# A change to a kernel

A Trainium2 kernel in raw Bass. Each change is traced through the code before it is run; then its result is given, and at the end why.

## The inputs

From the reference program:

~~~python
D_MODEL = 1024
BATCH = 1
SEQ = 256
DEPTH = 2
N_EVEN = (DEPTH + 1) // 2
N_ODD = DEPTH // 2
D_A = D_MODEL // 2
D_B = D_MODEL // 2
CONV_A = 31
CONV_B = 3
D_IN_EVEN = 2 * D_A + 3 * D_B
D_RNN = D_MODEL
RNN_BLOCK = 256
RNN_HEADS = D_RNN // RNN_BLOCK
CONV_C = 4
LRU_C = 8.0
N_EXPERTS = 16
N_EXPERT_GROUPS = 4
EXPERTS_PER_GROUP = N_EXPERTS // N_EXPERT_GROUPS
TOP_K = 2
D_EXPERT = D_MODEL
MOE_BLOCK = 128
LN_EPS = 1e-5
ALPHA = (2.0 * DEPTH) ** 0.25
BETA = (8.0 * DEPTH) ** -0.25
HEAD_DIM = 64
A_HEADS = 4
IDX_HEADS = 8
IDX_DIM = 64
DSA_TOPK_MAX = 256
DSA_IDX_SCALE = (IDX_HEADS ** -0.5) * (IDX_DIM ** -0.5)
B_HEADS = 4
MOBA_BLOCK = 256
MOBA_TOPK = 3
MOBA_Q_CHUNK = 64
C_HEADS = 8
Q_BLOCK = 128
D_FF = 2816
ROPE_THETA = 10000.0
RMS_EPS = 1e-6
A_WIDTH = A_HEADS * HEAD_DIM
B_WIDTH = B_HEADS * HEAD_DIM
C_WIDTH = C_HEADS * HEAD_DIM
MIX_WIDTH = A_WIDTH + B_WIDTH + C_WIDTH
IN_WIDTH = sum(IN_SIZES)
_drawn_inputs = setup_inputs
def setup_inputs(seed=0):
    out = dict(first_inputs(seed))
    for name, value in second_inputs(seed + 1).items():
        if name != "x":
            out[name + "_2"] = value
    return out
def setup_inputs(seed=0):
    import zlib
    import numpy as np
    out = dict(_drawn_inputs(seed))
    spreads = {}
    factors = {'even_a_ln_g': 2.682,
     'even_a_ln_b': 2.754,
     'odd_b_gate_a': 7.209,
     'odd_b_gate_x': 6.414,
     'a_q_norm_2': 6.952,
     'a_k_norm_2': 7.623,
     'b_q_norm_2': 7.714,
     'b_k_norm_2': 7.604,
     'c_q_norm_2': 6.119,
     'c_k_norm_2': 6.311}
    for name, (base, spread) in spreads.items():
        noise = np.random.default_rng([zlib.crc32(name.encode()), seed]).standard_normal(out[name].shape)
        drawn = base * np.exp(spread * noise) if base else spread * noise
        out[name] = __import__('jax').numpy.asarray(drawn.astype(out[name].dtype))
    for name, factor in factors.items():
        out[name] = (out[name] * factor).astype(out[name].dtype)
    return out
~~~

## The kernel

This version passes the check below. Parts that the changes do not touch are left out, as marked.

~~~python
from contextlib import ExitStack
import concourse.bass as bass
from concourse import mybir
ALU = mybir.AluOpType
ACT = mybir.ActivationFunctionType
AX = mybir.AxisListType.X
F32 = mybir.dt.float32
F32R = mybir.dt.float32r
I32 = mybir.dt.int32
P = 128
SEQ = 256
TB = SEQ // P
D = 1024
KC = D // P
SLOT = 2048
RAW_SLOTS = 6
SPLIT_SLOTS = 3
AHEAD = 3
DEPTH = 2
# ... lines 20 to 29 left out
NE = 16
NG = 4
EPG = NE // NG
CAP = 64
ROUNDS = SEQ // CAP
MOE_CHUNKS = 12
D_FF = 2816
FF_COLS = 256
FF_GROUPS = D_FF // FF_COLS
# ... lines 39 to 57 left out
C_ODD_IN = C_MOE0 + NE * MOE_CHUNKS
C_GATES = C_ODD_IN + 2 * (2 * D // 512)
# ... lines 60 to 80 left out
class N:
    def __init__(self, base, *terms):
        self.base, self.terms = base, terms
    def __add__(self, n):
        return N(self.base + n, *self.terms)
    def __sub__(self, n):
        return self + (-n)
    def times(self, m):
        return N(self.base * m, *[(r, k * m) for r, k in self.terms])
    def plus(self, reg, k):
        return N(self.base, *self.terms, (reg, k))
    @property
    def v(self):
        out = self.base
        for r, k in self.terms:
            out = r * k + out
        return out
# ... lines 98 to 103 left out
def build_program(nc, A, out, stop=99):
    ctx = ExitStack()
    with ctx:
        base = (nc.sbuf_base + 63) // 64 * 64
        place = [base]
        def at(name, shape, dt=F32):
            cols = 1
            for s in shape[1:]:
                cols *= s
            t = nc.alloc_sbuf_tensor_at(name, shape, dt, offset=place[0])
            place[0] += (cols * 4 + 31) // 32 * 32
            assert place[0] <= nc.sbuf_usable_end, name
            return t
        def sem(name):
            return ctx.enter_context(nc.semaphore(name))
# ... lines 119 to 124 left out
        ident = at("ident", [P, P])
        tri = at("tri", [P, 2 * P])
        tri_strict = at("tri_strict", [P, P])
        slot_ids = at("slot_ids", [P, ROUNDS, P])
# ... lines 129 to 143 left out
        std = at("std", [P, TB])
        rstd = at("rstd", [P, TB])
        nmr = at("nmr", [P, TB])
        sp8 = at("sp8", [P, 8])
# ... lines 148 to 153 stand in the diff
        region1 = place[0]
        vrows = [at(f"vrows{i}", [P, P]) for i in range(len(VEC_SETS))]
        place[0] = region1
        u_even = at("u_even", [P, TB, EVEN_IN])
# ... lines 158 to 175 left out
        X_hi = at("X_hi", [P, TB, D], F32R)
        X_lo = at("X_lo", [P, TB, D], F32R)
        xe = at("xe", [P, KC, 2 * CAP], F32R)
        pick = at("pick", [P, TB, P], F32R)
        pickT = at("pickT", [P, SEQ], F32R)
        gslot = at("gslot", [P, 1])
        gb = at("gb", [CAP, 2, 512])
        ub = at("ub", [CAP, 2, 512])
        heT = at("heT", [P, KC, 2 * CAP], F32R)
        Y_hi = at("Y_hi", [P, D], F32R)
        Y_lo = at("Y_lo", [P, D], F32R)
# ... lines 187 to 191 left out
        rank = at("rank", [P, TB, NE])
        top2 = at("top2", [P, TB, NE])
        gscore = at("gscore", [P, TB, NG])
        grank = at("grank", [P, TB, NG])
        gcmp = at("gcmp", [P, TB, NG, NG])
        gcmp2 = at("gcmp2", [P, TB, NG, NG])
        chosen = at("chosen", [P, TB, NE])
# ... lines 199 to 205 stand in the diff
        place[0] = region
        xn = at("xn", [P, TB, D])
        sg = at("sg", [P, 2, 512])
        hb = at("hb", [P, 512])
# ... lines 210 to 215 left out
        QK = at("QK", [P, TB, 2560])
# ... lines 217 to 239 left out
        acc = ctx.enter_context(nc.psum_tensor("acc", [P, 4, 512], F32))
        W = ctx.enter_context(nc.psum_tensor("W", [P, 4, 512], F32))
        landed = [sem(f"landed{i}") for i in range(RAW_SLOTS)]
        hi_ready = sem("hi_ready")
        lo_ready = sem("lo_ready")
        used = sem("used")
        small_in = sem("small_in")
        consts = sem("consts")
        vec_ps = sem("vec_ps")
        vecs_ok = sem("vecs_ok")
        wr_ok = sem("wr_ok")
        xt_ps, xt_hi_s, xt_lo_s = sem("xt_ps"), sem("xt_hi_s"), sem("xt_lo_s")
        tm_act, tm_dve = sem("tm_act"), sem("tm_dve")
        ln_in = sem("ln_in")
        ln_mv, ln_std, ln_rs = sem("ln_mv"), sem("ln_std"), sem("ln_rs")
        ln_x1a, ln_x0, ln_x1 = sem("ln_x1a"), sem("ln_x0"), sem("ln_x1")
        x_ready = sem("x_ready")
        ev = {n: sem("ev_" + n) for n in ("pad", "sig", "a", "bx", "tp", "tr", "conv", "back", "mv", "std", "an", "an_ps", "silu", "done")}
        od = {n: sem("od_" + n) for n in ("pad", "tp", "tr", "xc", "hi", "lo", "gates", "ri", "nla", "exp", "m2", "sqrt", "h", "out_hi", "done", "sp", "sp2")}
        rt = {n: sem("rt_" + n) for n in ("xhi", "xlo", "logits", "max", "exp", "chosen", "ranks", "counts", "ready")}
        me = {n: sem("me_" + n) for n in ("pick", "ga", "xe", "pt", "pte", "gb", "g", "sg", "ub", "h", "tr", "hh", "hT", "yh", "y", "sc")}
        rm = {n: sem("rm_" + n) for n in ("ssa", "ssd", "std", "rs", "xa", "xd")}
# ... lines 262 to 268 stand in the diff
            return c.base % RAW_SLOTS
        def split_slot(c):
# ... lines 271 to 276 stand in the diff
            w = heads * HD
            src = proj[:, :, src_at:src_at + w].rearrange("p b (h d) -> p b h d", d=HD)
            dst = QK[:, :, dst_at:dst_at + w].rearrange("p b (h d) -> p b h d", d=HD)
            tmp = scratch[:, :, 0:w].rearrange("p b (h d) -> p b h d", d=HD)
            for b in range(TB):
                eng.tensor_tensor(dst[:, b], src[:, b], ropeC[:, b:b + 1, :].to_broadcast([P, heads, HD]), ALU.mult)
                for lo, hi in ((0, 32), (32, 0)):
# ... lines 284 to 292 stand in the diff
                if c.terms or c.base >= RAW_SLOTS:
                    sp.wait_ge(lo_ready, (c - (RAW_SLOTS - 1)).v)
                k, n = shape
                dst = raw[slot_of(c)][:, 0:k * n].rearrange("p (k n) -> p k n", k=k)
# ... lines 297 to 304 stand in the diff
                for k in range(KC):
                    load(c0 + k, rows(w, k * P, 1, 0, D), (1, D))
            def moe(layer, c0):
                with sp.Fori(0, NE) as e:
                    w1 = A["moe_w1"][layer, bass.ds(e, 1)].rearrange("a k n -> (a k) n")
                    w3 = A["moe_w3"][layer, bass.ds(e, 1)].rearrange("a k n -> (a k) n")
                    w2 = A["moe_w2"][layer, bass.ds(e, 1)].rearrange("a k n -> (a k) n")
                    c = N(c0).plus(e, MOE_CHUNKS)
                    i = 0
                    for n in range(2):
                        for w in (w1, w3):
                            for half in range(2):
                                load(c + i, rows(w, 512 * half, 4, 512 * n, 512), (4, 512))
                                i += 1
# ... lines 319 to 324 stand in the diff
                wd = A[f"ffn{which}_w_down_2"][bass.ds(l, 1)].rearrange("a k n -> (a k) n")
                def up(w, c, j):
                    src = w[:, bass.ds(j * FF_COLS, FF_COLS)].rearrange("(k p) n -> p k n", p=P)
                    load(c, src, (KC, FF_COLS))
                def down(c, j):
                    src = wd[bass.ds(j * FF_COLS, FF_COLS), :].rearrange("(k p) n -> p k n", p=P)
# ... lines 331 to 337 stand in the diff
                        up(wu, c + 1, i * 2 + (t + 1))
                        down(c + 2, i * 2 + t)
                down(c0 + (FF_CHUNKS - 1), FF_GROUPS - 1)
            projection(N(C_EVEN_IN), A["even_w_in"][0], EVEN_IN // 512, 512)
            out_projection(N(C_EVEN_OUT), A["even_w_out"][0])
# ... lines 343 to 349 stand in the diff
                out_projection(N(C_ODD_OUT), A["odd_w_out"][0])
            if stop >= 3:
                moe(1, C_MOE1)
            if stop >= 4:
                with sp.Fori(0, DEPTH) as l:
                    c0 = N(C_LAYERS).plus(l, LAYER_CHUNKS)
                    ffn(c0 + C_FFN1, l, 1)
                    w_in = A["w_in_2"][bass.ds(l, 1)].rearrange("a k n -> (a k) n")
                    w_out = A["w_out_2"][bass.ds(l, 1)].rearrange("a k n -> (a k) n")
                    projection(c0 + C_MIX_IN, w_in, IN_GROUPS, IN_COLS)
                    out_projection(c0 + C_MIX_OUT, w_out)
                    ffn(c0 + C_FFN2, l, 2)
                sp.wait_ge(x_ready, X_LAYERS + 3 * DEPTH)
            if stop < 4:
# ... lines 364 to 369 stand in the diff
        @block.gpsimd
        def _(pool):
            g = nc.gpsimd
            pool.dma_start(x[:], A["x"].rearrange("a (b p) d -> p (a b) d", p=P)).then_inc(small_in, 16)
            for i, names in enumerate(VEC_SETS):
                r = 0
                for name, n in names:
                    a = A[name]
                    dims = "abcd"[:len(a.shape)]
                    flat = a.rearrange(f"{' '.join(dims)} -> ({' '.join(dims)})")
# ... lines 380 to 382 left out
            pool.dma_start(wr[:], A["w_router"].rearrange("(k p) e -> p k e", p=P)).then_inc(small_in, 16)
            pool.dma_start(br[:], A["b_router"].partition_broadcast(P)).then_inc(small_in, 16)
            pool.dma_start(ropeC[:], A["rope_cos"].rearrange("(b p) d -> p b d", p=P)).then_inc(small_in, 16)
            pool.dma_start(ropeS[:], A["rope_sin"].rearrange("(b p) d -> p b d", p=P)).then_inc(small_in, 16)
            def load_ln(i):
                which, layer = 1 + i % 2, i // 2
                pool.dma_start(lng[:], A[f"ln{which}_g"][layer].partition_broadcast(P)).then_inc(ln_in, 16)
                pool.dma_start(lnb[:], A[f"ln{which}_b"][layer].partition_broadcast(P)).then_inc(ln_in, 16)
# ... lines 391 to 440 left out
        def _(act):
            s = nc.scalar
            def split(c, cols=SLOT):
                act.wait_ge(landed[slot_of(c)], landed_count(c).v)
                if c.terms or c.base >= SPLIT_SLOTS:
                    act.wait_ge(used, (c - (SPLIT_SLOTS - 1)).v)
                s.activation(w_hi[split_slot(c)][:, 0:cols], raw[slot_of(c)][:, 0:cols], ACT.Copy).then_inc(hi_ready, 1)
            def transposed(call, gain=None):
                for q in range(4):
                    act.wait_ge(xt_ps, (call.times(4) + (q + 1)).v)
                    if gain is None:
                        last = s.activation(xT_hi[:, 2 * q:2 * q + 2, :].rearrange("p a t -> p (a t)"), W[:, q, :], ACT.Copy)
                    else:
                        for kk in range(2):
                            last = s.activation(xT_hi[:, 2 * q + kk, :], W[:, q, kk * SEQ:(kk + 1) * SEQ], ACT.Copy,
                                                scale=gain(2 * q + kk))
                    last.then_inc(xt_hi_s, 1)
            def projection(c0, dst, groups, n):
                for j in range(groups):
                    split(c0 + (2 * j + AHEAD), n_after(c0 + (2 * j + AHEAD)))
                    act.wait_ge(used, (c0 + (2 * j + 2)).v)
                    s.activation(dst[:, 0, n * j:n * (j + 1)], W[:, (2 * j) % 4, 0:n], ACT.Copy).then_inc(tm_act, 1)
                    split(c0 + (2 * j + 1 + AHEAD), n_after(c0 + (2 * j + 1 + AHEAD)))
# ... lines 464 to 470 left out
            def layer_norm(i):
# ... lines 472 to 474 left out
                s.activation(x[:, 1, :], x[:, 1, :], ACT.Identity, bias=nmr[:, 1:2], scale=rstd[:, 1:2]).then_inc(ln_x1a, 1)
# ... lines 476 to 506 left out
            s.activation(xT_hi[:, 0:4, :], a2[:], ACT.Copy).then_inc(ev["silu"], 1)
# ... lines 508 to 516 left out
            def experts(layer, c0):
                i = layer
                transposed(N(1 + 2 * layer))
                s.activation(X_hi[:], x[:], ACT.Copy).then_inc(rt["xhi"], 1)
                act.wait_ge(rt["max"], i + 1)
                s.activation(prob[:], prob[:], ACT.Exp).then_inc(rt["exp"], 1)
                for half in range(2):
                    act.wait_ge(me["ga"], 34 * layer + half + 1)
                    s.activation(xe[:, 4 * half:4 * half + 4, :], W[:, 3, :], ACT.Copy).then_inc(me["xe"], 1)
                with act.Fori(0, NE) as e:
# ... lines 527 to 529 left out
                    def bottom(dst, bank, n, after, name):
                        act.wait_ge(used, (c + after).v)
                        s.activation(dst[:, n, :], W[CAP:P, bank, :], ACT.Copy).then_inc(me[name], 1)
                    def silu(n):
                        act.wait_ge(me["g"], (two + (n + 1)).v)
                        s.activation(gb[:, n, :], gb[:, n, :], ACT.Silu).then_inc(me["sg"], 1)
                    def hidden_hi(n):
                        act.wait_ge(me["tr"], (two + (n + 1)).v)
                        s.activation(heT[:, 4 * n:4 * n + 4, 0:CAP],
                                     W[:, 3, 256 * n:256 * n + 256].rearrange("p (k t) -> p k t", t=CAP),
                                     ACT.Copy).then_inc(me["hh"], 1)
# ... lines 541 to 545 left out
                    s.activation(gslot[:], W[:, 3, SEQ:SEQ + 1], ACT.Copy).then_inc(me["pte"], 1)
# ... lines 547 to 560 left out
                    hidden_hi(1)
                    split(c + 13)
                    for half in range(2):
                        act.wait_ge(me["ga"], (N(34 * layer + half + 3).plus(e, 2)).v)
                        s.activation(xe[:, 4 * half:4 * half + 4, :], W[:, 3, :], ACT.Copy).then_inc(me["xe"], 1)
                        if half == 0:
                            split(c + 14)
# ... lines 568 to 573 stand in the diff
            if stop >= 2:
                transposed(N(2))
                projection(N(C_ODD_IN), u_odd, 2 * D // 512, 512)
                act.wait_ge(od["pad"], 1)
                for i in range(8):
# ... lines 579 to 584 left out
                act.wait_ge(od["sp"], 1)
# ... lines 586 to 589 left out
                s.activation(xT_hi[:], xc[:], ACT.Copy).then_inc(od["hi"], 1)
# ... lines 591 to 602 left out
                s.activation(xT_hi[:], xc[:], ACT.Copy).then_inc(od["out_hi"], 1)
# ... lines 604 to 608 left out
            def rms(call):
# ... lines 610 to 613 left out
                s.activation(std[:], std[:], ACT.Sqrt, bias=rmeps[:], scale=1.0 / D).then_inc(rm["std"], 1)
                act.wait_ge(rm["rs"], (call + 1).v)
                s.activation(xn[:, 0, :], x[:, 0, :], ACT.Copy, scale=rstd[:, 0:1]).then_inc(rm["xa"], 1)
# ... lines 617 to 619 left out
            def ffn(c0, last):
                def silu(parity, consumed):
                    act.wait_ge(used, consumed.v)
                    s.activation(sg[:, parity, :], W[:, 2 * parity, :], ACT.Silu).then_inc(ff["sg"], 1)
# ... lines 624 to 642 left out
            def mixer(l, c0):
                lay = N(0, (l, 1))
                c = c0 + C_MIX_IN
                for j in range(IN_GROUPS):
                    split(c + (2 * j + 3), 4 * IN_COLS if 2 * j + 3 < 16 else D)
                    act.wait_ge(used, (c + (2 * j + 2)).v)
                    s.activation(proj[:, 0, IN_COLS * j:IN_COLS * (j + 1)], W[:, (2 * j) % 4, 0:IN_COLS],
                                 ACT.Copy).then_inc(tm_act, 1)
# ... lines 651 to 660 left out
                s.activation(hrs[:], hsum[:], ACT.Sqrt, bias=rmeps[:], scale=1.0 / HD).then_inc(mx["std"], 1)
# ... lines 662 to 668 left out
                s.activation(QK[:, :, 960:1024], QK[:, :, 896:960], ACT.Copy).then_inc(mx["dup"], 1)
                for i in range(0, 10, 2):
                    act.wait_ge(mx["qkt"], (lay.times(10) + (i + 1)).v)
# ... lines 672 to 709 left out
        def _(dve):
# ... lines 711 to 720 left out
            def transposed(call, gain=None):
                for q in range(4):
                    dve.wait_ge(xt_hi_s, (call.times(4) + (q + 1)).v)
                    hi = xT_hi[:, 2 * q:2 * q + 2, :].rearrange("p a t -> p (a t)").bitcast(F32)
                    lo = xT_lo[:, 2 * q:2 * q + 2, :].rearrange("p a t -> p (a t)")
                    if gain is None:
                        last = v.tensor_tensor(lo, W[:, q, :], hi, ALU.subtract)
                    else:
                        for kk in range(2):
                            cols = slice(kk * SEQ, (kk + 1) * SEQ)
# ... lines 731 to 733 left out
            def projection(c0, dst, groups, n):
                for j in range(groups):
                    rest(c0 + (2 * j + AHEAD), n_after(c0 + (2 * j + AHEAD)))
                    dve.wait_ge(used, (c0 + (2 * j + 2)).v)
                    v.tensor_copy(dst[:, 1, n * j:n * (j + 1)], W[:, (2 * j + 1) % 4, 0:n]).then_inc(tm_dve, 1)
                    rest(c0 + (2 * j + 1 + AHEAD), n_after(c0 + (2 * j + 1 + AHEAD)))
# ... lines 740 to 829 left out
            v.tensor_tensor(xT_lo[:, 0:4, :], a2[:], xT_hi[:, 0:4, :].bitcast(F32), ALU.subtract).then_inc(ev["done"], 1)
# ... lines 831 to 844 left out
            def experts(layer, c0):
                i = layer
                transposed(N(1 + 2 * layer))
                dve.wait_ge(rt["xhi"], i + 1)
                v.tensor_tensor(X_lo[:], x[:], X_hi[:].bitcast(F32), ALU.subtract).then_inc(rt["xlo"], 1)
                dve.wait_ge(rt["logits"], i + 1)
# ... lines 851 to 857 left out
                v.drain().then_inc(rt["max"], 1)
                dve.wait_ge(rt["exp"], i + 1)
# ... lines 860 to 878 left out
                v.drain().then_inc(rt["chosen"], 1)
# ... lines 880 to 886 left out
                dve.wait_ge(rt["ranks"], i + 1)
# ... lines 888 to 894 left out
                v.drain().then_inc(rt["ready"], 1)
                def pick_tokens(e):
                    for b in range(TB):
                        last = v.tensor_scalar(pick[:, b, :], slot_ids[:, 0, :], pos[:, b, e], None, ALU.is_equal)
                    last.then_inc(me["pick"], 1)
                pick_tokens(slice(0, 1))
                with dve.Fori(0, NE) as e:
# ... lines 902 to 907 left out
                    def hidden(bank, n):
# ... lines 909 to 911 left out
                        v.tensor_tensor(ub[:, n, :], ub[:, n, :], gb[:, n, :], ALU.mult).then_inc(me["h"], 1)
                    def hidden_lo(n):
                        dve.wait_ge(me["hh"], (two + (n + 1)).v)
                        v.tensor_tensor(heT[:, 4 * n:4 * n + 4, CAP:2 * CAP],
                                        W[:, 3, 256 * n:256 * n + 256].rearrange("p (k t) -> p k t", t=CAP),
                                        heT[:, 4 * n:4 * n + 4, 0:CAP].bitcast(F32), ALU.subtract).then_inc(me["hT"], 1)
                    rest(c + 3)
                    rest(c + 4)
                    add_bottom(gb, 0, 0, "gb").then_inc(me["g"], 1)
# ... lines 921 to 925 left out
                    add_bottom(gb, 2, 1, "gb").then_inc(me["g"], 1)
# ... lines 927 to 931 left out
                    pick_tokens(bass.ds(e + 1, 1))
                    rest(c + 11)
                    rest(c + 12)
                    hidden_lo(1)
                    rest(c + 13)
                    rest(c + 14)
# ... lines 938 to 943 stand in the diff
            if stop >= 2:
                v.memset(xrT[:, :, 0:CONV_C - 1], 0.0).then_inc(od["pad"], 1)
                v.scalar_tensor_tensor(spt[:, 0, :], vecs[:, VEC_AT["odd_lam"]:VEC_AT["odd_lam"] + 8], -1.0,
                                       vecs[:, VEC_AT["odd_lam"]:VEC_AT["odd_lam"] + 8], ALU.mult, ALU.max).then_inc(od["sp"], 1)
                transposed(N(2))
                projection(N(C_ODD_IN), u_odd, 2 * D // 512, 512)
# ... lines 950 to 959 left out
                dve.sem_inc(od["xc"], 1)
# ... lines 961 to 977 left out
                dve.wait_ge(od["hi"], 1)
                v.tensor_tensor(xT_lo[:], xc[:], xT_hi[:].bitcast(F32), ALU.subtract).then_inc(od["lo"], 1)
# ... lines 980 to 989 left out
                v.scalar_tensor_tensor(lru_t[:].rearrange("p a t -> p (a t)"), xc[:].rearrange("p a t -> p (a t)"), 1.0,
                                       lru_t[:].rearrange("p a t -> p (a t)"), ALU.add, ALU.mult).then_inc(od["m2"], 1)
# ... lines 992 to 999 left out
                dve.wait_ge(od["out_hi"], 1)
                v.tensor_tensor(xT_lo[:], xc[:], xT_hi[:].bitcast(F32), ALU.subtract).then_inc(od["done"], 1)
# ... lines 1002 to 1023 left out
            def ffn(c0, sg0, last):
                def hidden(parity, consumed, n):
# ... lines 1026 to 1029 left out
                    hi, lo = (t[:, parity].rearrange("p a t -> p (a t)") for t in (hT_hi, hT_lo))
# ... lines 1031 to 1054 left out
            def mixer(l, c0):
# ... lines 1056 to 1127 left out
                def finish(u):
# ... lines 1129 to 1136 left out
                    if grp >= 2:
                        v.drain()
                        flat = attn[:, b, 256 * grp:256 * (grp + 1)]
# ... lines 1140 to 1178 left out
        def _(pe):
# ... lines 1180 to 1189 left out
            def wait_xT(call):
                pe.wait_ge(xt_lo_s, (call + 1).times(4).v)
# ... lines 1192 to 1195 left out
            def projection(c0, groups, n, before):
                for j in range(groups):
                    for half in range(2):
                        c = c0 + (2 * j + half)
                        pe.wait_ge(lo_ready, (c + 1).v)
                        if half == 0 and j >= 2:
                            pe.wait_ge(tm_act, (before + (j - 1)).v)
                            pe.wait_ge(tm_dve, (before + (j - 1)).v)
                        hi, lo = w_hi[split_slot(c)], w_lo[split_slot(c)]
                        for k in range(4):
                            kc = 4 * half + k
                            for b in range(TB):
                                tok = slice(b * P, (b + 1) * P)
                                last = exact(W[:, (2 * j + b) % 4, 0:n], xT_hi[:, kc, tok], xT_lo[:, kc, tok],
                                             hi[:, k * n:(k + 1) * n], lo[:, k * n:(k + 1) * n], kc == 0, kc == KC - 1)
                        last.then_inc(used, 1)
            def into_acc(c, kn, a_hi, a_lo, first, final):
                pe.wait_ge(lo_ready, (c + 1).v)
                hi, lo = w_hi[split_slot(c)], w_lo[split_slot(c)]
                for k in range(kn):
                    for b in range(TB):
                        tok = slice(b * P, (b + 1) * P)
                        st, sp_ = first and k == 0, final and k == kn - 1
                        for n in range(2):
                            cols = slice(k * D + 512 * n, k * D + 512 * (n + 1))
                            t.matmul(acc[:, 2 * b + n, :], a_hi(k)[:, tok], hi[:, cols], start=st, stop=False)
                            t.matmul(acc[:, 2 * b + n, :], a_hi(k)[:, tok], lo[:, cols], start=False, stop=False)
                        for n in range(2):
                            cols = slice(k * D + 512 * n, k * D + 512 * (n + 1))
# ... lines 1225 to 1261 left out
            for i in range(2):
                for kk in range(2):
                    c = 2 * i + kk
                    for b in range(TB):
                        last = t.transpose(W[:, 2 + i, kk * SEQ + b * P:kk * SEQ + (b + 1) * P], an[:, b, c * P:(c + 1) * P], ident[:])
# ... lines 1267 to 1272 stand in the diff
                wait_xT(N(1 + 2 * layer))
                pe.wait_ge(wr_ok, 1)
                for b in range(TB):
                    tok = slice(b * P, (b + 1) * P)
                    for k in range(KC):
                        last = exact(W[:, 0, b * NE:(b + 1) * NE], xT_hi[:, k, tok], xT_lo[:, k, tok],
                                     wr_hi[:, k, :], wr_lo[:, k, :], k == 0, k == KC - 1)
                last.then_inc(rt["logits"], 1)
                pe.wait_ge(rt["xhi"], i + 1)
                for n in range(4):
                    t.matmul(acc[:, n, :], zeros[:], X_hi[:, 0, 0:512], start=True, stop=False, skip_group_check=True)
                pe.wait_ge(rt["chosen"], i + 1)
                ones = tri[:, P:2 * P]
                t.matmul(W[:, 1, 0:NE], tri_strict[:], top2[:, 0, :], start=True, stop=True)
                t.matmul(W[:, 1, NE:2 * NE], ones, top2[:, 0, :], start=True, stop=False)
# ... lines 1288 to 1307 stand in the diff
                    two = one.times(2)
                    xes = N(34 * layer).plus(e, 2)
                    def chunk(c, bank, first):
                        pe.wait_ge(lo_ready, (c + 1).v)
                        for k in range(4):
                            kc = k + (0 if first else 4)
                            cols = slice(512 * k, 512 * (k + 1))
# ... lines 1315 to 1317 left out
                    def turn_hidden(n):
                        pe.wait_ge(me["h"], (two + (n + 1)).v)
                        for k in range(4):
                            turn = t.matmul if k == 0 else t.transpose
# ... lines 1322 to 1324 left out
                    def down(c, i):
                        pe.wait_ge(lo_ready, (c + 1).v)
                        for k in range(2):
                            kc = 2 * i + k
                            for w in (w_hi, w_lo):
                                for n in range(2):
                                    cols = slice(k * D + 512 * n, k * D + 512 * (n + 1))
                                    last = t.matmul(W[:, 1 + n, :], heT[:, kc, :], w[split_slot(c)][:, cols],
                                                    start=(kc == 0 and w is w_hi), stop=(kc == KC - 1 and w is w_lo))
                        last.then_inc(used, 1)
                    pe.wait_ge(me["xe"], (xes + 2).v)
                    chunk(c, 0, True)
                    chunk(c + 1, 0, False)
                    for b in range(TB):
                        t.transpose(W[:, 3, b * P:(b + 1) * P], pick[:, b, :].bitcast(F32), ident[:])
# ... lines 1340 to 1347 stand in the diff
                    chunk(c + 5, 2, False)
                    pe.wait_ge(me["pte"], (one + 1).v)
                    turn_hidden(0)
                    chunk(c + 6, 0, True)
                    chunk(c + 7, 0, False)
                    pe.wait_ge(me["hT"], (two + 1).v)
                    pe.wait_ge(me["g"], (two + 2).v)
                    down(c + 8, 0)
                    down(c + 9, 1)
                    turn_hidden(1)
# ... lines 1358 to 1374 stand in the diff
                transposes(N(2), x, ((x_ready, 3),))
                wait_xT(N(2))
                projection(N(C_ODD_IN), 2 * D // 512, 512, N(5))
                pe.wait_ge(tm_act, 9)
# ... lines 1379 to 1388 left out
                ga, gx = N(C_GATES), N(C_GATES + 1)
                pe.wait_ge(lo_ready, C_GATES + 2)
                pe.wait_ge(od["tr"], 8)
                pe.wait_ge(od["lo"], 1)
                for h in range(RNN_HEADS):
                    for jc in range(2):
# ... lines 1395 to 1397 left out
                        for part, c in enumerate((ga, gx)):
                            for ic in range(2):
                                cols = slice((2 * h + ic) * 256 + jc * P, (2 * h + ic) * 256 + (jc + 1) * P)
# ... lines 1401 to 1404 left out
                pe.wait_ge(od["done"], 1)
# ... lines 1406 to 1408 left out
            def ffn(c0, h0):
                def up(c, bank):
                    pe.wait_ge(lo_ready, (c + 1).v)
                    hi, lo = w_hi[split_slot(c)], w_lo[split_slot(c)]
                    for f in range(2):
                        for kc in range(KC):
                            cols = slice(kc * FF_COLS + f * P, kc * FF_COLS + (f + 1) * P)
                            last = exact_w(W[:, bank, f * SEQ:(f + 1) * SEQ], hi[:, cols], lo[:, cols], kc)
                    last.then_inc(used, 1)
# ... lines 1418 to 1421 left out
                def down(c, parity, n, first, final):
                    pe.wait_ge(ff["hT"], n.v)
                    into_acc(c, 2, lambda k: hT_hi[:, parity, k, :], lambda k: hT_lo[:, parity, k, :], first, final)
                up(c0, 0)
                up(c0 + 1, 1)
                first = True
# ... lines 1428 to 1438 left out
            def mixer(l, c0):
# ... lines 1440 to 1442 left out
                for i in range(10):
                    if i >= 4:
                        pe.wait_ge(mx["qkta" if i % 2 == 0 else "qktd"], (lay.times(5) + ((i - 4) // 2 + 1)).v)
# ... lines 1446 to 1450 left out
                pe.wait_ge(mx["qkta"], (lay + 1).times(5).v)
                pe.wait_ge(mx["qktd"], (lay + 1).times(5).v)
# ... lines 1453 to 1462 left out
                pe.wait_ge(mx["relu"], (lay + 1).times(2).v)
                pe.wait_ge(mx["nlf"], (lay + 1).v)
                def scores(u):
                    b, grp = u // 4, u % 4
                    if u >= 2:
                        pe.wait_ge(mx["sb"], (lay.times(8) + (u - 1)).v)
# ... lines 1469 to 1521 left out
def kernel(**inputs):
# ... lines 1523 to 1527 left out
    arrays, A = {}, {}
    for name, a in {**inputs, "rope_cos": cos, "rope_sin": sin}.items():
        a = np.ascontiguousarray(a)
        arrays[f"in_{name}"] = a
        A[name] = nc.dram_tensor(f"in_{name}", a.shape, mybir.dt.from_np(a.dtype), kind="ExternalInput").ap()
# ... lines 1533 to 1536 left out
~~~

## The check

Each version is built for the chip and then run in the instruction-level simulator with its race detector on. The run must end, and the outputs must be finite and agree with the reference within bounds. A version can fail by a data race, a semaphore race, a deadlock, NaN or inf, wrong values, a read of memory that it has not written, or a refusal by the build. The simulator fills memory that was never written with NaN and refuses most reads of bytes that still belong to an earlier tile.

## Change 1, to the kernel above

~~~diff
--- before.py
+++ after.py
@@ -148,6 +148,7 @@
         spt = at("spt", [P, 4, 8])
         head_gain = at("head_gain", [P, 6, HD])
         fb = at("fb", [P, C_HEADS])
+        count_i = at("count_i", [P, 1], I32)
         region = place[0]
         lng = at("lng", [P, D])
         lnb = at("lnb", [P, D])
@@ -199,7 +200,6 @@
         pos = at("pos", [P, TB, NE + 1])
         gate = at("gate", [P, TB, NE])
         count_max = at("count_max", [P, 1])
-        count_i = at("count_i", [P, 1], I32)
         ov_raw = at("ov_raw", [P, D])
         ov_hi = at("ov_hi", [P, D], F32R)
         ov_lo = at("ov_lo", [P, D], F32R)
@@ -262,7 +262,7 @@
         ff = {n: sem("ff_" + n) for n in ("sg", "h", "hT")}
         mx = {n: sem("mx_" + n) for n in ("in", "sq", "ss", "std", "ng", "qkp", "qkd", "dup", "qkt", "qkta", "qktd", "is", "relu",
                                           "bias", "z", "e", "ln", "nlf", "s", "sb", "p", "t", "te", "o", "at", "x", "cg", "ib")}
-        ov = {n: sem("ov_" + n) for n in ()}
+        ov = [{n: sem(f"ov{i}_" + n) for n in ("landed", "hi", "lo", "free", "tensor", "scalar", "vector")} for i in range(DEPTH)]
         stored = sem("stored")
         block = ctx.enter_context(nc.Block())
         def slot_of(c):
@@ -271,6 +271,16 @@
             return c.base % SPLIT_SLOTS
         def landed_count(c):
             return N(16 * (c.base // RAW_SLOTS + 1), *[(r, 16 * (k // RAW_SLOTS)) for r, k in c.terms])
+        OV_STEPS = {"tensor": ("gathered0", "gathered1", "turned", "hidden_turned", "added"),
+                    "scalar": ("tokens0", "tokens1", "choice", "lower_halves", "gated", "hidden_hi", "out_hi"),
+                    "vector": ("pick", "gate_sum", "hidden", "hidden_lo", "out_lo")}
+        def ov_done(o, step, k):
+            engine = next(n for n, steps in OV_STEPS.items() if step in steps)
+            steps = OV_STEPS[engine]
+            return o[engine], (k.times(len(steps)) + (steps.index(step) + 1)).v
+        def crowded(eng, layer, later=0):
+            eng.wait_ge(rt["ready"], layer + 1)
+            return eng.If(eng.value_load(count_i[0:1, 0:1], min_val=0, max_val=SEQ) > later * SEQ + CAP)
         def vec(name, i):
             return vecs[:, VEC_AT[name] + i:VEC_AT[name] + i + 1]
         def rotate(eng, src_at, dst_at, heads, scratch):
@@ -284,9 +294,8 @@
                     sin = ropeS[:, b:b + 1, lo:lo + 32].to_broadcast([P, heads, 32])
                     eng.tensor_tensor(tmp[:, b, :, lo:lo + 32], src[:, b, :, hi:hi + 32], sin, ALU.mult)
             eng.drain()
-            eng.tensor_tensor(dst_flat(dst_at, w), dst_flat(dst_at, w), scratch[:, :, 0:w], ALU.add)
-        def dst_flat(at0, w):
-            return QK[:, :, at0:at0 + w]
+            flat = QK[:, :, dst_at:dst_at + w]
+            eng.tensor_tensor(flat, flat, scratch[:, :, 0:w], ALU.add)
         @block.sync
         def _(sp):
             def load(c, src, shape):
@@ -297,8 +306,8 @@
                 sp.dma_start(dst, src).then_inc(landed[slot_of(c)], 16)
             def rows(w, r0, k, c0, n):
                 return w[r0:r0 + k * P, c0:c0 + n].rearrange("(k p) n -> p k n", p=P)
-            def projection(c0, w, groups, n):
-                for j in range(groups):
+            def projection(c0, w, groups, n, first=0):
+                for j in range(first, groups):
                     for half in range(2):
                         load(c0 + (2 * j + half), rows(w, 512 * half, 4, n * j, n), (4, n))
             def out_projection(c0, w):
@@ -319,6 +328,16 @@
                     for k in range(4):
                         load(c + i, rows(w2, 256 * k, 2, 0, D), (2, D))
                         i += 1
+            def more_rounds(layer, crowd):
+                o = ov[layer]
+                with crowd:
+                    with sp.Fori(0, ROUNDS - 1) as r:
+                        with sp.Fori(0, NE) as e:
+                            for i, name in enumerate(("moe_w1", "moe_w3", "moe_w2")):
+                                w = A[name][layer, bass.ds(e, 1)].rearrange("a k n -> (a k) n")
+                                for kc in range(KC):
+                                    sp.wait_ge(o["free"], N(KC * i + kc + 1, (r, 24 * NE), (e, 24)).v)
+                                    sp.dma_start(ov_raw[:], w[kc * P:(kc + 1) * P, :]).then_inc(o["landed"], 16)
             def ffn(c0, l, which):
                 wg = A[f"ffn{which}_w_gate_2"][bass.ds(l, 1)].rearrange("a k n -> (a k) n")
                 wu = A[f"ffn{which}_w_up_2"][bass.ds(l, 1)].rearrange("a k n -> (a k) n")
@@ -331,7 +350,14 @@
                     load(c, src, (2, D))
                 up(wg, c0, 0)
                 up(wu, c0 + 1, 0)
-                with sp.Fori(0, (FF_GROUPS - 1) // 2) as i:
+                for j in range(2):
+                    c = c0 + (2 + 3 * j)
+                    up(wg, c, j + 1)
+                    up(wu, c + 1, j + 1)
+                    down(c + 2, j)
+                    if j == 0 and which == 1:
+                        more_rounds(1, crowded(sp, 1, l))
+                with sp.Fori(1, (FF_GROUPS - 1) // 2) as i:
                     for t in range(2):
                         c = (c0 + (2 + 3 * t)).plus(i, 6)
                         up(wg, c, i * 2 + (t + 1))
@@ -343,7 +369,9 @@
             if stop >= 1:
                 moe(0, C_MOE0)
             if stop >= 2:
-                projection(N(C_ODD_IN), A["odd_w_in"][0], 2 * D // 512, 512)
+                projection(N(C_ODD_IN), A["odd_w_in"][0], 3, 512)
+                more_rounds(0, crowded(sp, 0))
+                projection(N(C_ODD_IN), A["odd_w_in"][0], 2 * D // 512, 512, 3)
                 for i, name in enumerate(("odd_w_gate_a", "odd_w_gate_x")):
                     src = A[name].rearrange("a h (c p) j -> p (a h c) j", p=P)
                     load(N(C_GATES + i), src, (8, 256))
@@ -364,6 +392,7 @@
                 if stop % 2:
                     for k in range(3):
                         load(N((C_MOE0, C_ODD_IN, C_MOE1, C_LAYERS)[stop] + k), A["moe_w2"][0, 0][0:256].rearrange("(k p) n -> p k n", p=P), (2, D))
+                    more_rounds(stop // 2, crowded(sp, stop // 2))
                 sp.wait_ge(x_ready, stop + 2)
             sp.dma_start(out.rearrange("a (b p) d -> p (a b) d", p=P), x[:]).then_inc(stored, 16)
             sp.wait_ge(stored, 16)
@@ -568,6 +597,36 @@
                     act.wait_ge(used, (c + MOE_CHUNKS).v)
                     act.wait_ge(me["pte"], (one + 1).v)
                     s.activation(Y_hi[:], W[:, 1:3, :].rearrange("p a n -> p (a n)"), ACT.Copy, scale=gslot[:]).then_inc(me["yh"], 1)
+                with crowded(act, layer):
+                    more_rounds(layer)
+            def more_rounds(layer):
+                o = ov[layer]
+                with act.Fori(0, ROUNDS - 1) as r:
+                    with act.Fori(0, NE) as e:
+                        k = N(0, (r, NE), (e, 1))
+                        def split_rows(i):
+                            c = k.times(24) + i
+                            act.wait_ge(o["landed"], (c + 1).times(16).v)
+                            s.activation(ov_hi[:], ov_raw[:], ACT.Copy).then_inc(o["hi"], 1)
+                        for half in range(2):
+                            act.wait_ge(*ov_done(o, f"gathered{half}", k))
+                            s.activation(xe[:, 4 * half:4 * half + 4, :], W[:, 3, :], ACT.Copy).then_inc(o["scalar"], 1)
+                        act.wait_ge(*ov_done(o, "turned", k))
+                        s.activation(pickT[:], W[:, 0, 0:SEQ], ACT.Copy)
+                        s.activation(gslot[:], W[:, 0, SEQ:SEQ + 1], ACT.Copy).then_inc(o["scalar"], 1)
+                        for i in range(2 * KC):
+                            split_rows(i)
+                        act.wait_ge(o["free"], (k.times(24) + (2 * KC + 1)).v)
+                        s.activation(gb[:], W[CAP:P, 0:2, :], ACT.Copy)
+                        s.activation(ub[:], W[CAP:P, 2:4, :], ACT.Copy).then_inc(o["scalar"], 1)
+                        act.wait_ge(*ov_done(o, "gate_sum", k))
+                        s.activation(gb[:], gb[:], ACT.Silu).then_inc(o["scalar"], 1)
+                        act.wait_ge(*ov_done(o, "hidden_turned", k))
+                        s.activation(heT[:, :, 0:CAP], W[:, 0, :].rearrange("p (k t) -> p k t", t=CAP), ACT.Copy).then_inc(o["scalar"], 1)
+                        for i in range(2 * KC, 3 * KC):
+                            split_rows(i)
+                        act.wait_ge(o["free"], (k.times(24) + (3 * KC + 1)).v)
+                        s.activation(Y_hi[:], W[:, 1:3, :].rearrange("p a n -> p (a n)"), ACT.Copy, scale=gslot[:]).then_inc(o["scalar"], 1)
             if stop >= 1:
                 experts(0, C_MOE0)
                 layer_norm(1)
@@ -938,6 +997,39 @@
                     dve.wait_ge(me["yh"], (one + 1).v)
                     v.scalar_tensor_tensor(Y_lo[:], W[:, 1:3, :].rearrange("p a n -> p (a n)"), gslot[:, 0:1],
                                            Y_hi[:].bitcast(F32), ALU.mult, ALU.subtract).then_inc(me["y"], 1)
+                with crowded(dve, layer):
+                    more_rounds(layer)
+            def more_rounds(layer):
+                o = ov[layer]
+                dve.wait_ge(me["ga"], 34 * (layer + 1))
+                with dve.Fori(0, ROUNDS - 1) as r:
+                    with dve.Fori(0, NE) as e:
+                        k = N(0, (r, NE), (e, 1))
+                        def rest_rows(i):
+                            dve.wait_ge(o["hi"], (k.times(24) + (i + 1)).v)
+                            v.tensor_tensor(ov_lo[:], ov_raw[:], ov_hi[:].bitcast(F32), ALU.subtract).then_inc(o["lo"], 1)
+                        v.drain()
+                        for b in range(TB):
+                            last = v.tensor_scalar(pick[:, b, :], slot_ids[:, bass.ds(r + 1, 1), :].rearrange("p a s -> p (a s)"),
+                                                   pos[:, b, bass.ds(e, 1)], None, ALU.is_equal)
+                        last.then_inc(o["vector"], 1)
+                        for i in range(2 * KC):
+                            rest_rows(i)
+                        dve.wait_ge(*ov_done(o, "lower_halves", k))
+                        v.tensor_tensor(gb[:], W[0:CAP, 0:2, :], gb[:], ALU.add).then_inc(o["vector"], 1)
+                        v.tensor_tensor(ub[:], W[0:CAP, 2:4, :], ub[:], ALU.add)
+                        v.drain()
+                        dve.wait_ge(*ov_done(o, "gated", k))
+                        v.tensor_tensor(ub[:], ub[:], gb[:], ALU.mult).then_inc(o["vector"], 1)
+                        dve.wait_ge(*ov_done(o, "hidden_hi", k))
+                        v.tensor_tensor(heT[:, :, CAP:2 * CAP], W[:, 0, :].rearrange("p (k t) -> p k t", t=CAP),
+                                        heT[:, :, 0:CAP].bitcast(F32), ALU.subtract).then_inc(o["vector"], 1)
+                        for i in range(2 * KC, 3 * KC):
+                            rest_rows(i)
+                        dve.wait_ge(*ov_done(o, "out_hi", k))
+                        v.scalar_tensor_tensor(Y_lo[:], W[:, 1:3, :].rearrange("p a n -> p (a n)"), gslot[:, 0:1],
+                                               Y_hi[:].bitcast(F32), ALU.mult, ALU.subtract).then_inc(o["vector"], 1)
+                        dve.wait_ge(*ov_done(o, "added", k))
             if stop >= 1:
                 experts(0, C_MOE0)
                 layer_norm(1, me["sc"], NE)
@@ -1267,6 +1359,21 @@
                 last.then_inc(ev["an_ps"], 1)
             pe.wait_ge(ev["done"], 1)
             out_projection(N(C_EVEN_OUT))
+            def gather(half, done):
+                for k in range(4):
+                    for part, X in enumerate((X_hi, X_lo)):
+                        for b in range(TB):
+                            kc = 4 * half + k
+                            last = t.matmul(W[:, 3, k * P + part * CAP:k * P + (part + 1) * CAP], X[:, b, kc * P:(kc + 1) * P],
+                                            pick[:, b, 0:CAP], start=(b == 0), stop=(b == TB - 1))
+                last.then_inc(done, 1)
+            def scatter(done):
+                for b in range(TB):
+                    for Y in (Y_hi, Y_lo):
+                        for n in range(2):
+                            last = t.matmul(acc[:, 2 * b + n, :], pickT[:, b * P:(b + 1) * P], Y[:, 512 * n:512 * (n + 1)],
+                                            start=False, stop=False, skip_group_check=True)
+                last.then_inc(done, 1)
             def experts(layer, c0):
                 i = layer
                 transposes(N(1 + 2 * layer), x, ((x_ready, 2 + 2 * layer),))
@@ -1288,20 +1395,12 @@
                 t.matmul(W[:, 1, NE:2 * NE], tri_strict[:], top2[:, 1, :], start=False, stop=True)
                 t.matmul(W[:, 1, 2 * NE:3 * NE], ones, top2[:, 0, :], start=True, stop=False)
                 t.matmul(W[:, 1, 2 * NE:3 * NE], ones, top2[:, 1, :], start=False, stop=True).then_inc(rt["ranks"], 1)
-                def gather(half):
-                    for k in range(4):
-                        for part, X in enumerate((X_hi, X_lo)):
-                            for b in range(TB):
-                                kc = 4 * half + k
-                                last = t.matmul(W[:, 3, k * P + part * CAP:k * P + (part + 1) * CAP], X[:, b, kc * P:(kc + 1) * P],
-                                                pick[:, b, 0:CAP], start=(b == 0), stop=(b == TB - 1))
-                    last.then_inc(me["ga"], 1)
                 pe.wait_ge(rt["xlo"], i + 1)
                 pe.wait_ge(me["pick"], 17 * layer + 1)
                 for half in range(2):
                     if half:
                         pe.wait_ge(me["xe"], 34 * layer + 1)
-                    gather(half)
+                    gather(half, me["ga"])
                 with pe.Fori(0, NE) as e:
                     c = N(c0).plus(e, MOE_CHUNKS)
                     one = N(NE * layer).plus(e, 1)
@@ -1340,8 +1439,6 @@
                     for b in range(TB):
                         last = t.matmul(W[:, 3, SEQ:SEQ + 1], pick[:, b, :].bitcast(F32), gate[:, b, bass.ds(e, 1)], start=(b == 0), stop=(b == TB - 1))
                     last.then_inc(me["pt"], 1)
-                    if True:
-                        pe.wait_ge(me["pick"], N(17 * layer + 1).plus(e, 1).v)
                     chunk(c + 2, 1, True)
                     chunk(c + 3, 1, False)
                     chunk(c + 4, 2, True)
@@ -1358,17 +1455,59 @@
                     pe.wait_ge(me["hT"], (two + 2).v)
                     down(c + 10, 2)
                     pe.wait_ge(me["pick"], N(17 * layer + 2).plus(e, 1).v)
-                    gather(0)
+                    gather(0, me["ga"])
                     down(c + 11, 3)
                     pe.wait_ge(me["xe"], (xes + 3).v)
-                    gather(1)
+                    gather(1, me["ga"])
                     pe.wait_ge(me["y"], (one + 1).v)
-                    for b in range(TB):
-                        for Y in (Y_hi, Y_lo):
+                    scatter(me["sc"])
+                pe.wait_ge(me["xe"], 34 * (layer + 1))
+                with crowded(pe, layer):
+                    more_rounds(layer)
+            def more_rounds(layer):
+                o = ov[layer]
+                pe.sem_inc(o["free"], 1)
+                with pe.Fori(0, ROUNDS - 1) as r:
+                    with pe.Fori(0, NE) as e:
+                        k = N(0, (r, NE), (e, 1))
+                        pe.wait_ge(*ov_done(o, "pick", k))
+                        for half in range(2):
+                            if half:
+                                pe.wait_ge(*ov_done(o, "tokens0", k))
+                            gather(half, o["tensor"])
+                        for b in range(TB):
+                            t.transpose(W[:, 0, b * P:(b + 1) * P], pick[:, b, :].bitcast(F32), ident[:])
+                        for b in range(TB):
+                            last = t.matmul(W[:, 0, SEQ:SEQ + 1], pick[:, b, :].bitcast(F32), gate[:, b, bass.ds(e, 1)],
+                                            start=(b == 0), stop=(b == TB - 1))
+                        last.then_inc(o["tensor"], 1)
+                        pe.wait_ge(*ov_done(o, "tokens1", k))
+                        pe.wait_ge(*ov_done(o, "choice", k))
+                        for i in range(2 * KC):
+                            pe.wait_ge(o["lo"], (k.times(24) + (i + 1)).v)
+                            kc = i % KC
                             for n in range(2):
-                                last = t.matmul(acc[:, 2 * b + n, :], pickT[:, b * P:(b + 1) * P].bitcast(F32R) if False else pickT[:, b * P:(b + 1) * P],
-                                                Y[:, 512 * n:512 * (n + 1)], start=False, stop=False, skip_group_check=True)
-                    last.then_inc(me["sc"], 1)
+                                cols = slice(512 * n, 512 * (n + 1))
+                                out = W[:, 2 * (i // KC) + n, :]
+                                t.matmul(out, xe[:, kc, :], ov_hi[:, cols], start=(kc == 0), stop=False)
+                                last = t.matmul(out, xe[:, kc, :], ov_lo[:, cols], start=False, stop=(kc == KC - 1))
+                            last.then_inc(o["free"], 1)
+                        pe.wait_ge(*ov_done(o, "hidden", k))
+                        for kc in range(KC):
+                            turn = t.matmul if kc == 0 else t.transpose
+                            last = turn(W[:, 0, kc * CAP:(kc + 1) * CAP], ub[:, kc // 4, (kc % 4) * P:(kc % 4 + 1) * P],
+                                        ident[0:CAP, 0:CAP], **({"start": True, "stop": True} if kc == 0 else {}))
+                        last.then_inc(o["tensor"], 1)
+                        pe.wait_ge(*ov_done(o, "hidden_lo", k))
+                        for kc in range(KC):
+                            pe.wait_ge(o["lo"], (k.times(24) + (2 * KC + kc + 1)).v)
+                            for n in range(2):
+                                cols = slice(512 * n, 512 * (n + 1))
+                                t.matmul(W[:, 1 + n, :], heT[:, kc, :], ov_hi[:, cols], start=(kc == 0), stop=False)
+                                last = t.matmul(W[:, 1 + n, :], heT[:, kc, :], ov_lo[:, cols], start=False, stop=(kc == KC - 1))
+                            last.then_inc(o["free"], 1)
+                        pe.wait_ge(*ov_done(o, "out_lo", k))
+                        scatter(o["tensor"])
             if stop >= 1:
                 experts(0, C_MOE0)
             if stop >= 2:
~~~

### Trace

1. The diff, in its order.
   - `count_i` (4 bytes, 32 when padded) moves from the MoE part of the overlaid region to before `region`.
   - `ov` becomes two sets of seven semaphores.
   - `OV_STEPS`, `ov_done` and `crowded` are added. `dst_flat` is inlined.
   - SP: `projection` gains `first`, `more_rounds` streams 24 rows of [P, D] per expert through `ov_raw`, `ffn` is unrolled for j=0,1, and the odd projection is split at group 3.
   - Scalar, Vector and PE each gain `more_rounds`. It touches `pick`, `xe`, `pickT`, `gslot`, `gb`, `ub`, `heT`, `Y_hi`, `Y_lo`, `ov_*`, W banks 0-3 and `acc`.
   - PE: `gather` and `scatter` are hoisted, an `if True` wait on `me["pick"]` goes, and a wait on `me["xe"]` is added.

2. `count_i`. Does a later phase overwrite it before SP reads it at l=1? It now lies below `region`, so `xn`, `QK` and the rest cannot cover it. Its writer lies in left-out Vector lines. `crowded` waits `rt["ready"] >= layer+1`, after a drain. Layer 1's write against layer 0's reads: every engine that reads it then does work that Vector's layer 1 depends on. SP, for instance, must first load the remaining `odd_w_in` chunks. Closed. Growth is 32 bytes, so no sum is made.

3. Semaphore total: 6 landed, 8 general, 3 xt, 2 tm, 7 ln, 1 x_ready, 14 ev, 17 od, 9 rt, 16 me, 6 rm, 3 ff, 28 mx, 14 ov and 1 stored make 135. The Trainium skill's overview gives 256.

4. SP unroll in `ffn`. The old loop at i=0 gave chunks c0+2 (t=0, up 1, down 0) and c0+5 (t=1, up 2, down 1). The new j=0,1 give `c0 + (2 + 3 * j)`, up j+1, down j: the same. The loop then runs i=1..4 with `.plus(i, 6)`, i=1 giving c0+8. Equal.

5. Does SP stall the others? Layer 1: five chunks c0..c0+4 are queued before the If. Load c0+4 waits `lo_ready` of c0-1, met by main-loop splits. The last expert's `split(c + 14)` needs chunk c0+2, which has been issued. Layer 0: groups 0-2 are six chunks, and the last waits `lo_ready >= C_ODD_IN`, met when the final MoE chunk is split. The three chunks that the last expert splits ahead are loaded. No cycle. At l=1 the test is count > 256+64, false for a count up to 256, matching the other engines, which run layer 1's rounds once.

6. Step counts per k. Scalar increments: two tokens, one after `gslot`, one after `ub`, Silu, `heT`, `Y_hi`: 7 against 7 names. Vector: pick, gb, product, heT low, Y_lo: 5. PE: two gathers, turned, hidden_turned, scatter: 5. The order equals each tuple's. For k=0 `added` is 5, for k=1 10, for k=47 240.

7. The `ov_raw` stream. `free` starts at 1 through `pe.sem_inc`. SP row 0 waits 1, row 1 waits 2, row 16 waits 17, row 23 waits 24. At e=1 row 0 waits 25, which is 1+24. The last, r=2 e=15 row 23, waits 768+360+24=1152, and PE reaches 1153. Scalar waits landed 16(c+1), one DMA in flight, so the full increment is unambiguous, as the Trainium skill's DMA page demands. `ov_hi` is rewritten only after the next row landed, hence after PE released the previous one. PE first waited `lo`, so Vector's read of `ov_raw` and `ov_hi` was over. Could the sequencer-side `sem_inc` release too early? PE does not read `ov_*` in that layer's rounds before it, and the earlier users of these and of aliased bytes belong to finished phases. Closed.

8. Entry into the rounds. Vector waits `me["ga"] >= 34*(layer+1)`: 2+32 gathers per layer, so the last gather has finished reading `pick`. PE waits `me["xe"] >= 34*(layer+1)`: 2+32 copies, so bank 3 is free. Earlier `me["y"]` waits free banks 1 and 2, and `me["hT"]` and `me["h"]` cover bank 0.

9. PE trip k. `gather(0)` writes bank 3. Its readers at k-1 finished before `hidden`, which PE awaited. `gather(1)` waits `tokens0`. Pick transposes go to bank 0, whose last readers finished before `hidden_lo` k-1. Would a plain transpose accumulate on set bits there, since `turn` uses a matmul for its first piece? The even block transposes `an` plainly over all 512 columns of banks 2 and 3, already filled by projection groups. Whichever start last cleared those banks left bits set on its own columns, and that code yields right values, so a plain transpose overwrites. The gate column then uses `start=(b == 0)`, and b=1 accumulates with no clear between. Closed.

10. Before the row matmuls PE waits `tokens1` and `choice`, so banks 3 and 0 are read. Rows 0-7 (w1) fill banks 0,1, rows 8-15 (w3) banks 2,3. Starts at kc=0 clear one bank each, the groups interleaved at one time lie in different banks. Scalar waits `free` 24k+17, all 16 done, and copies the lower halves. Vector waits `lower_halves` before reading the same banks, so Scalar and Vector never meet in one bank.

11. Vector: gb sum signals `gate_sum`, ub sum, drain, wait `gated`, product. Scalar's Silu on `gb` overlaps only the ub sum, which touches neither `gb` nor its bytes. PE turns `ub` into bank 0 after `hidden`. Eight 64-column pieces fill 512 columns, matching `heT`'s `(k t)` view. `hidden_hi` then `hidden_lo` serialise bank 0.

12. Down: PE waits `hidden_lo`, writes banks 1,2, and waits `lo` 24k+17..24k+24. Scalar waits `free` 24k+25. `gslot` read after Scalar's own write: PE passed `choice` before any of those increments, so the write is complete. The previous reader of `gslot`, Vector's `Y_lo` at k-1, precedes `turned` at k through `out_lo`. `Y_hi` and `pickT` are rewritten only after PE work issued behind the last scatter. Vector's `v.drain()` precedes each new pick, and `added` at k-1 frees `pick`.

13. Operands. `slot_ids[:, bass.ds(r + 1, 1), :]` reaches index 3 of 4. Its `pos` scalar uses the main loop's form. `ov_hi` and `ov_lo` are F32R against F32R `xe` and `heT`. Each Vector op has at most one PSUM tensor. The copy from W[64:128] to partitions 0-63 is the form of `bottom`.

14. Removed wait: `me["pick"] >= 17*layer+1+e`. Before the loop PE waits 17*layer+1, and each trip ends waiting 17*layer+2+e, so it was already satisfied. `scatter` emits the same matmuls as the old code. If `dst_flat` has another use, it lies in left-out lines.

15. After the rounds. Vector waits `added` for all 48 trips before `layer_norm` reads `acc`, so the old `me["sc"]` wait is complemented. Without crowding every engine that reads `count_i` skips its rounds, and `sem_inc` is skipped too.

16. Weighing: no fault found. The riskiest new access is the shared `ov_raw` and `ov_hi` buffer across four engines, closed by `sp.wait_ge(o["free"], ...)` together with PE's wait on `o["lo"]`. The left-out count computation and register use inside the nested loops remain uncertain. The forecast is a pass.

Verdict before the run: it passes the check (chance of passing: 80 in 100).

### Result

The version passed the check.

## Why change 1 passed

A near version read memory that it had not written, or went out of bounds:

~~~text
RuntimeError: Attempt to read data for sbuf tensor count_i_137 (id: 94) accessed memory that's potentially conflicting with
  - attn_158 (line 113, 
~~~

From that version to this one:

~~~diff
--- before.py
+++ after.py
@@ -149,4 +149,5 @@
         head_gain = at("head_gain", [P, 6, HD])
         fb = at("fb", [P, C_HEADS])
+        count_i = at("count_i", [P, 1], I32)
         region = place[0]
         lng = at("lng", [P, D])
@@ -200,5 +201,4 @@
         gate = at("gate", [P, TB, NE])
         count_max = at("count_max", [P, 1])
-        count_i = at("count_i", [P, 1], I32)
         ov_raw = at("ov_raw", [P, D])
         ov_hi = at("ov_hi", [P, D], F32R)
~~~

The change adds a late read of `count_i`. SP calls `more_rounds(1, crowded(sp, 1, l))` inside the layers' `ffn`, and `crowded` does `eng.value_load(count_i[0:1, 0:1], ...)` for both values of `l`.

By the trip `l` = 1 the first layer's mixer has run. Its tile `QK` is placed after `place[0] = region`; the line that places `attn` is left out, but the message shows that it covered the old place of `count_i`. The line that keeps the read right is `count_i = at("count_i", [P, 1], I32)` printed directly above `region = place[0]`: nothing placed from `region` on can share its bytes.

The near version differs in that line's place alone. There `count_i` stood after `count_max`, among the overlaid MoE tiles, and its message says that the read of `count_i_137` meets memory "potentially conflicting with" `attn_158`. The message names the tile but not the reading instruction; SP's load in `ffn` is the likely one. The rule, that most reads of bytes now belonging to another tile are refused, comes from the stated check and the message.

By reading, the semaphore order in the rounds holds too: `sp.wait_ge(o["free"], ...)` holds each row's load back until PE has freed the row before it, and Vector's last wait on `added` precedes the normalisation.

On a chip. No chip run of this version is shown, and a pass in the simulator leaves that open.

The trace in hindsight. The forecast was right. Step 2 decided it: it asked about SP's read at `l` = 1 and closed it with the new place below `region`. The last step nevertheless named `ov_raw` and `ov_hi` as the riskiest access; the near version shows that `count_i` was a place where this change breaks.

Step 9 is weak: it closes the plain transposes into bank 0 by analogy with the even block's passing code. The run settles the values only if the rounds were entered, and no printed line shows the count for these inputs. Steps 2 and 16 leave the write of `count_i` to left-out lines; step 15 leans on the unprinted body of `layer_norm`.

To carry over. When a change adds a later read of a small tile in an overlaid region, find the last phase that reads it and check that no tile placed over its bytes is written before then.
